# A change to a kernel

A Trainium2 kernel in raw Bass for eight cores. Each change is traced through the code before it is run; then its result is given, and at the end why.

## The reference

~~~python
import jax, jax.numpy as jnp
from jax import lax
D_MODEL = 1024
BATCH = 8
SEQ = 4096
DEPTH = 4
GRID_W = 64
CTX_LEN = 256
D_FF = 2752
N_MOD = 9
EPS = 1e-6
D_FOURIER = D_MODEL // 2
FOURIER_CH = 128
FOURIER_GROUPS = D_FOURIER // FOURIER_CH
D_SGU = D_MODEL // 2
SGU_CH = 128
SGU_GROUPS = D_SGU // SGU_CH
CHUNK = 128
HEAD_DIM = 128
N_HEADS = D_MODEL // HEAD_DIM
N_KV_HEADS = 2
GROUP = N_HEADS // N_KV_HEADS
ROPE_AXIS_DIM = HEAD_DIM // 2
ROPE_THETA = 10000.0
Q_BLOCK = 128
def rms_norm(x, g):
    xf = x.astype(jnp.float32)
    y = xf * lax.rsqrt(jnp.mean(jnp.square(xf), axis=-1, keepdims=True) + EPS)
    return (y * g.astype(jnp.float32)).astype(x.dtype)
def adaln(cvec, w_mod, b_mod):
    m = jax.nn.silu(cvec) @ w_mod + b_mod
    m = m.reshape(m.shape[0], 1, N_MOD, D_MODEL)
    return [m[:, :, i] for i in range(N_MOD)]
def modulated_norm(x, g, shift, scale):
    return rms_norm(x, g) * (1 + scale) + shift
def swiglu(h, w_gu, w_down):
    gate, up = jnp.split(h @ w_gu, 2, axis=-1)
    return (jax.nn.silu(gate) * up) @ w_down
def ffn_half_step(x, mods, g, w_gu, w_down):
    shift, scale, gate = mods
    return x + 0.5 * gate * swiglu(modulated_norm(x, g, shift, scale), w_gu, w_down)
def fourier_mix(a):
    b_, n, _ = a.shape
    a4 = a.reshape(b_, n, FOURIER_GROUPS, FOURIER_CH).astype(jnp.float32)
    f = jnp.fft.fftn(a4, axes=(1, 3), norm="ortho").real
    return f.reshape(b_, n, D_FOURIER).astype(a.dtype)
def chunk_sgu(u, v, g_v, w_s, b_s):
    b_, n, _ = v.shape
    vh = rms_norm(v.reshape(b_, n, SGU_GROUPS, SGU_CH), g_v)
    vc = vh.reshape(b_, n // CHUNK, CHUNK, SGU_GROUPS, SGU_CH)
    mixed = jnp.einsum('hpq,bcqhd->bcphd', w_s, vc) + b_s.T[None, None, :, :, None]
    return u * mixed.reshape(b_, n, D_SGU)
def fourier_sgu_mixer(h, w_in, g_v, w_s, b_s, w_out):
    a, uv = jnp.split(h @ w_in, [D_FOURIER], axis=-1)
    u, v = jnp.split(jax.nn.gelu(uv), 2, axis=-1)
    out = jnp.concatenate([fourier_mix(a), chunk_sgu(u, v, g_v, w_s, b_s)], axis=-1)
    return out @ w_out
def axial_angles(rows):
    row = jnp.repeat(jnp.arange(rows, dtype=jnp.float32), GRID_W)
    col = jnp.tile(jnp.arange(GRID_W, dtype=jnp.float32), rows)
    inv_freq = ROPE_THETA ** (-jnp.arange(0, ROPE_AXIS_DIM, 2, dtype=jnp.float32) / ROPE_AXIS_DIM)
    return row[:, None] * inv_freq, col[:, None] * inv_freq
def rotate(x, ang):
    full = jnp.concatenate([ang, ang], axis=-1)[:, None, :]
    cos = jnp.cos(full).astype(x.dtype)
    sin = jnp.sin(full).astype(x.dtype)
    x1, x2 = jnp.split(x, 2, axis=-1)
    return x * cos + jnp.concatenate([-x2, x1], axis=-1) * sin
def axial_rope(x, ang_row, ang_col):
    xr, xc = jnp.split(x, 2, axis=-1)
    return jnp.concatenate([rotate(xr, ang_row), rotate(xc, ang_col)], axis=-1)
def project_kv(kv, g_k):
    b_, n, _ = kv.shape
    k, v = jnp.split(kv, 2, axis=-1)
    k = rms_norm(k.reshape(b_, n, N_KV_HEADS, HEAD_DIM), g_k)
    return k, v.reshape(b_, n, N_KV_HEADS, HEAD_DIM)
def project_q(q, g_q):
    b_, n, _ = q.shape
    return rms_norm(q.reshape(b_, n, N_HEADS, HEAD_DIM), g_q)
def gqa_attend(q, k, v):
    b_, nq = q.shape[:2]
    qg = q.reshape(b_, nq, N_KV_HEADS, GROUP, HEAD_DIM)
    s = jnp.einsum('bqkgd,bskd->bkgqs', qg, k, preferred_element_type=jnp.float32) * (HEAD_DIM ** -0.5)
    p = jax.nn.softmax(s, axis=-1).astype(v.dtype)
    o = jnp.einsum('bkgqs,bskd->bqkgd', p, v)
    return o.reshape(b_, nq, N_HEADS * HEAD_DIM)
def blocked_attention(q, k_all, v_all):
    b_, n = q.shape[:2]
    n_blk = n // Q_BLOCK
    qb = jnp.moveaxis(q.reshape(b_, n_blk, Q_BLOCK, N_HEADS, HEAD_DIM), 1, 0)
    o = lax.map(lambda qblk: gqa_attend(qblk, k_all, v_all), qb)
    return jnp.moveaxis(o, 0, 1).reshape(b_, n, N_HEADS * HEAD_DIM)
def setup_inputs(seed: int = 0) -> dict:
    key = jax.random.key(seed)
    ks = jax.random.split(key, 24)
    n_even = (DEPTH + 1) // 2
    n_odd = DEPTH // 2
    def nrm(k, shape, fan_in, s=1.0):
        return s * jax.random.normal(k, shape, jnp.float32) * (fan_in ** -0.5)
    def gain(k, shape):
        return 1.0 + 0.05 * jax.random.normal(k, shape, jnp.float32)
    return {
        "x": jax.random.normal(ks[0], (BATCH, SEQ, D_MODEL), jnp.float32),
        "c": jax.random.normal(ks[1], (BATCH, D_MODEL), jnp.float32),
        "ctx": jax.random.normal(ks[2], (BATCH, CTX_LEN, D_MODEL), jnp.float32),
        "c_ctx": jax.random.normal(ks[3], (D_MODEL,), jnp.float32),
        "w_mod": nrm(ks[4], (DEPTH, D_MODEL, N_MOD * D_MODEL), D_MODEL, 0.5),
        "b_mod": 0.02 * jax.random.normal(ks[5], (DEPTH, N_MOD * D_MODEL), jnp.float32),
        "g_ffn1": gain(ks[6], (DEPTH, D_MODEL)),
        "w_ffn1_gu": nrm(ks[7], (DEPTH, D_MODEL, 2 * D_FF), D_MODEL),
        "w_ffn1_down": nrm(ks[8], (DEPTH, D_FF, D_MODEL), D_FF),
        "g_mix": gain(ks[9], (DEPTH, D_MODEL)),
        "g_ffn2": gain(ks[10], (DEPTH, D_MODEL)),
        "w_ffn2_gu": nrm(ks[11], (DEPTH, D_MODEL, 2 * D_FF), D_MODEL),
        "w_ffn2_down": nrm(ks[12], (DEPTH, D_FF, D_MODEL), D_FF),
        "g_final": gain(ks[13], (D_MODEL,)),
        "w_in_ab": nrm(ks[14], (n_even, D_MODEL, D_FOURIER + 2 * D_SGU), D_MODEL),
        "g_v": gain(ks[15], (n_even, SGU_GROUPS, SGU_CH)),
        "w_s": nrm(ks[16], (n_even, SGU_GROUPS, CHUNK, CHUNK), CHUNK, 0.5),
        "b_s": 1.0 + 0.02 * jax.random.normal(ks[17], (n_even, SGU_GROUPS, CHUNK), jnp.float32),
        "w_out_ab": nrm(ks[18], (n_even, D_FOURIER + D_SGU, D_MODEL), D_FOURIER + D_SGU),
        "w_qkv": nrm(ks[19], (n_odd, D_MODEL, (N_HEADS + 2 * N_KV_HEADS) * HEAD_DIM), D_MODEL),
        "g_q": gain(ks[20], (n_odd, HEAD_DIM)),
        "g_k": gain(ks[21], (n_odd, HEAD_DIM)),
        "w_o": nrm(ks[22], (n_odd, N_HEADS * HEAD_DIM, D_MODEL), N_HEADS * HEAD_DIM),
    }
def reference(x, c, ctx, c_ctx, w_mod, b_mod, g_ffn1, w_ffn1_gu, w_ffn1_down, g_mix,
              g_ffn2, w_ffn2_gu, w_ffn2_down, g_final, w_in_ab, g_v, w_s, b_s, w_out_ab,
              w_qkv, g_q, g_k, w_o):
    n_tok = x.shape[1]
    ROWS = n_tok // GRID_W
    ang_row, ang_col = axial_angles(ROWS)
    q_cols = N_HEADS * HEAD_DIM
    for l in range(DEPTH):
        last = l == DEPTH - 1
        even = l % 2 == 0
        j = l // 2
        mx = adaln(c, w_mod[l], b_mod[l])
        mc = adaln(c_ctx[None], w_mod[l], b_mod[l])
        ctx_live = (not last) or (not even)
        x = ffn_half_step(x, mx[0:3], g_ffn1[l], w_ffn1_gu[l], w_ffn1_down[l])
        if ctx_live:
            ctx = ffn_half_step(ctx, mc[0:3], g_ffn1[l], w_ffn1_gu[l], w_ffn1_down[l])
        hx = modulated_norm(x, g_mix[l], mx[3], mx[4])
        if even:
            out_x = fourier_sgu_mixer(hx, w_in_ab[j], g_v[j], w_s[j], b_s[j], w_out_ab[j])
            if not last:
                hc = modulated_norm(ctx, g_mix[l], mc[3], mc[4])
                out_c = fourier_sgu_mixer(hc, w_in_ab[j], g_v[j], w_s[j], b_s[j], w_out_ab[j])
        else:
            hc = modulated_norm(ctx, g_mix[l], mc[3], mc[4])
            qkv_x = hx @ w_qkv[j]
            q_x = axial_rope(project_q(qkv_x[..., :q_cols], g_q[j]), ang_row, ang_col)
            k_x, v_x = project_kv(qkv_x[..., q_cols:], g_k[j])
            k_x = axial_rope(k_x, ang_row, ang_col)
            if last:
                k_c, v_c = project_kv(hc @ w_qkv[j][:, q_cols:], g_k[j])
            else:
                qkv_c = hc @ w_qkv[j]
                k_c, v_c = project_kv(qkv_c[..., q_cols:], g_k[j])
                q_c = project_q(qkv_c[..., :q_cols], g_q[j])
                out_c = gqa_attend(q_c, k_c, v_c) @ w_o[j]
            k_all = jnp.concatenate([k_x, k_c], axis=1)
            v_all = jnp.concatenate([v_x, v_c], axis=1)
            out_x = blocked_attention(q_x, k_all, v_all) @ w_o[j]
        x = x + mx[5] * out_x
        x = ffn_half_step(x, mx[6:9], g_ffn2[l], w_ffn2_gu[l], w_ffn2_down[l])
        if not last:
            ctx = ctx + mc[5] * out_c
            ctx = ffn_half_step(ctx, mc[6:9], g_ffn2[l], w_ffn2_gu[l], w_ffn2_down[l])
    return rms_norm(x, g_final)
~~~

## The kernel

This version passes the check below. Parts that the changes do not touch are left out, as marked.

~~~python
import numpy as np
from contextlib import ExitStack
import ml_dtypes
import concourse.bass as bass
import concourse.mybir as mybir
from concourse.bass_utils import run_bass_kernel_spmd
F32 = mybir.dt.float32
BF16 = mybir.dt.bfloat16
AF = mybir.ActivationFunctionType
ALU = mybir.AluOpType
AX = mybir.AxisListType
D = 1024
# ... lines 13 to 15 left out
KC = 8
# ... lines 17 to 19 left out
HD = 128
NH = 8
NKV = 2
class Res:
    __slots__ = ("w", "r")
    def __init__(self):
        self.w = None
        self.r = {}
def mkres(n):
    return [Res() for _ in range(n)]
# ... lines 30 to 33 left out
class Prog:
    def __init__(self, nc, es):
        self.nc = nc
        self.es = es
        self.eng = {}
        for name, e in (("pe", nc.tensor), ("act", nc.scalar), ("dve", nc.vector),
                        ("pool", nc.gpsimd), ("sp", nc.sync)):
            sem = es.enter_context(nc.semaphore("s_" + name))
            self.eng[name] = dict(e=e, sem=sem, cnt=0, seen={})
# ... lines 43 to 45 left out
    def chan(self, kind="sp"):
        lst = self.ch_kind.setdefault(kind, [])
        idx = self.ch_kidx.get(kind, 0)
        if idx == len(lst):
            sem = self.es.enter_context(self.nc.semaphore("c%s%d" % (kind, idx)))
            c = Chan(sem)
            lst.append(c)
            self.pool_ch.append(c)
        self.ch_kidx[kind] = idx + 1
        return lst[idx]
# ... lines 56 to 65 left out
    def _deps(self, en, reads, writes):
        evs = {}
        def add(ev):
# ... lines 69 to 73 left out
        for r in reads:
            add(r.w)
        for r in writes:
            add(r.w)
            for ev in r.r.values():
                add(ev)
# ... lines 80 to 89 left out
    def op(self, en, fn, reads=(), writes=()):
        self._deps(en, reads, writes)
        E = self.eng[en]
        ins = fn(E["e"])
        E["cnt"] += 1
        ins.then_inc(E["sem"], 1)
        ev = (E["sem"], E["cnt"], en)
        self._commit(ev, reads, writes)
        return ev
    def dma(self, en, ch, out, in_, reads=(), writes=()):
        self._deps(en, reads, writes)
        E = self.eng[en]
        ins = E["e"].dma_start(out=out, in_=in_)
        ch.cnt += 16
        ins.then_inc(ch.sem, 16)
        ev = (ch.sem, ch.cnt, None)
        self._commit(ev, reads, writes)
        return ev
    def barrier(self):
        sp = self.eng["sp"]
        for name, E in self.eng.items():
            if name != "sp" and E["cnt"] > 0:
                self._wait("sp", (E["sem"], E["cnt"], name))
        for c in self.pool_ch:
            if c.cnt:
                self._wait("sp", (c.sem, c.cnt, None))
        sp["cnt"] += 1
        sp["e"].sem_inc(sp["sem"], 1)
        ev = (sp["sem"], sp["cnt"], "sp")
        for name in self.eng:
            if name != "sp":
# ... lines 121 to 129 left out
class Seq:
    def __init__(self, ap, T, s, nt):
        self.ap = ap
        self.T = T
        self.s = s
        self.nt = nt
        self.ntiles = T // nt
        self.res = mkres(self.ntiles)
    def tile_ap(self, i, c0=0, c1=KC):
        return self.ap[c0 * 128:c1 * 128, i * self.nt:(i + 1) * self.nt].rearrange(
            "(k p) t -> p k t", p=128)
_UID = [0]
SKIP = set()
def sb(es, nc, name, shape, dt):
    _UID[0] += 1
    return es.enter_context(nc.sbuf_tensor("%s_%d" % (name, _UID[0]), shape, dt))
def prologue(P, g):
    nc = P.nc
    L = g.L
    R_c = Res()
    P.op("dve", lambda e: e.memset(g.ones_dm[:, :], 1.0 / D), writes=[R_c])
# ... lines 151 to 157 stand in the diff
    P.dma("sp", ch, g.dftc_f[:, :, :], g.d_dftc.rearrange("a p n -> p a n"), writes=[R_c])
    P.op("dve", lambda e: e.tensor_copy(out=g.rotm[:, :], in_=g.rotm_f[:, :]), reads=[R_c], writes=[R_c])
    P.op("dve", lambda e: e.tensor_copy(out=g.dftc[:, :, :], in_=g.dftc_f[:, :, :]), reads=[R_c], writes=[R_c])
    with ExitStack() as es:
        crow = sb(es, nc, "crow", [1, 2, D], F32)
        grow = sb(es, nc, "grow", [1, 3 * L + 1, D], F32)
        qkrow = sb(es, nc, "qkrow", [1, 4, HD], F32)
        brow = sb(es, nc, "brow", [1, NMOD * D], F32)
        R_brow = Res()
        ch_b = P.chan()
        sc = sb(es, nc, "sc", [128, KC, 2], F32)
        NP = 9
        PW = NMOD * D // NP
        wm = [sb(es, nc, "wm%d" % i, [128, KC, PW], BF16) for i in range(2)]
        scb = sb(es, nc, "scb", [128, KC, 2], BF16)
        R_rows = Res()
        ch2 = P.chan()
        P.dma("sp", ch2, crow[0:1, 0, :], g.d_c[0:1, :], writes=[R_rows])
        P.dma("sp", ch2, crow[0:1, 1, :], g.d_cctx[0:1, :], writes=[R_rows])
        for n, dt_ in enumerate((g.d_gffn1, g.d_gmix, g.d_gffn2)):
            P.dma("sp", ch2, grow[0:1, n * L:(n + 1) * L, :], dt_[0:1, :, :], writes=[R_rows])
        P.dma("sp", ch2, grow[0:1, 3 * L, :], g.d_gfinal[0:1, :], writes=[R_rows])
        n_odd = max(L // 2, 1)
        P.op("dve", lambda e: e.memset(qkrow[0:1, :, :], 1.0), writes=[R_rows])
        P.dma("sp", ch2, qkrow[0:1, 0:n_odd, :], g.d_gq[0:1, :, :], writes=[R_rows])
        P.dma("sp", ch2, qkrow[0:1, 2:2 + n_odd, :], g.d_gk[0:1, :, :], writes=[R_rows])
        ps = g.ps
        Rp = g.Rps
        for k in range(KC):
            for s in range(2):
                P.op("pe", lambda e, k=k, s=s: e.matmul(ps[0][:, 2 * k + s:2 * k + s + 1],
                                                       lhsT=crow[0:1, s, k * 128:(k + 1) * 128],
                                                       rhs=g.one11[0:1, 0:1], start=True, stop=True),
                     reads=[R_rows, R_c], writes=[Rp[0]])
        R_sc = Res()
# ... lines 193 to 196 left out
        for n in range(ng):
            for k in range(KC):
                P.op("pe", lambda e, n=n, k=k: e.matmul(ps[1][:, n * KC + k:n * KC + k + 1],
                                                       lhsT=grow[0:1, n, k * 128:(k + 1) * 128],
                                                       rhs=g.one11[0:1, 0:1], start=True, stop=True),
                     reads=[R_rows, R_c], writes=[Rp[1]])
        for n in range(4):
            P.op("pe", lambda e, n=n: e.matmul(ps[1][:, ng * KC + n:ng * KC + n + 1],
                                               lhsT=qkrow[0:1, n, :], rhs=g.one11[0:1, 0:1],
                                               start=True, stop=True),
                 reads=[R_rows, R_c], writes=[Rp[1]])
        P.op("dve", lambda e: e.tensor_copy(out=g.gT[:, :, :].rearrange("p n k -> p (n k)"),
                                            in_=ps[1][:, 0:ng * KC]), reads=[Rp[1]], writes=[g.R_mods])
        P.op("dve", lambda e: e.tensor_copy(out=g.gqk[:, 0:4], in_=ps[1][:, ng * KC:ng * KC + 4]),
             reads=[Rp[1]], writes=[g.R_mods])
        P.op("dve", lambda e: e.tensor_scalar(out=g.gqk[:, 4:6], in0=g.gqk[:, 0:2], scalar1=float(HD) ** -0.5,
                                              scalar2=None, op0=ALU.mult), reads=[g.R_mods], writes=[g.R_mods])
        R_wm = mkres(2)
        chw = [P.chan("pool"), P.chan("pool")]
        pi = 0
        for l in range(L):
            P.dma("sp", ch_b, brow[0:1, :], g.d_bmod[0:1, l, :], writes=[R_brow])
            for pc in range(NP):
                slot = pi % 2
                P.dma("pool", chw[slot], wm[slot][:, :, :],
                      g.d_wmod[l, :, pc * PW:(pc + 1) * PW].rearrange("(k p) n -> p k n", p=128),
                      writes=[R_wm[slot]])
                bank = 2 + slot
                for cc in range(PW // 128):
                    gc = pc * (PW // 128) + cc
                    for k in range(KC):
                        P.op("pe", lambda e, k=k, cc=cc, slot=slot, bank=bank: e.matmul(
                            ps[bank][:, 2 * cc:2 * cc + 2], lhsT=wm[slot][:, k, cc * 128:(cc + 1) * 128],
                            rhs=scb[:, k, :], start=(k == 0), stop=False),
                            reads=[R_wm[slot], R_sc], writes=[Rp[bank]])
                    P.op("pe", lambda e, cc=cc, gc=gc, l=l, bank=bank: e.matmul(
                        ps[bank][:, 2 * cc:2 * cc + 2], lhsT=brow[0:1, gc * 128:(gc + 1) * 128],
                        rhs=g.one11[0:1, 0:2], start=False, stop=True),
                        reads=[R_brow, R_c], writes=[Rp[bank]])
                nch = PW // 128
                P.op("dve", lambda e, l=l, pc=pc, bank=bank, nch=nch: e.tensor_copy(
                    out=g.mods[:, l, pc * nch:(pc + 1) * nch, :].rearrange("p c s -> p (c s)"),
                    in_=ps[bank][:, 0:2 * nch]), reads=[Rp[bank]], writes=[g.R_mods])
                pi += 1
        for l in range(L):
            for n in range(3):
                sh_i, sc_i, gt_i = 3 * n, 3 * n + 1, 3 * n + 2
                P.op("dve", lambda e, l=l, n=n, sc_i=sc_i: e.tensor_scalar(
                    out=g.GS[:, l, n, :, :], in0=g.mods[:, l, sc_i * KC:(sc_i + 1) * KC, :], scalar1=1.0,
                    scalar2=None, op0=ALU.add), reads=[g.R_mods], writes=[g.R_mods])
                P.op("dve", lambda e, l=l, n=n: e.tensor_tensor(
                    out=g.GS[:, l, n, :, :], in0=g.GS[:, l, n, :, :],
                    in1=g.gT[:, n * L + l, :].unsqueeze(2).broadcast_to([128, KC, 2]), op=ALU.mult),
                    reads=[g.R_mods], writes=[g.R_mods])
                P.op("dve", lambda e, l=l, n=n, gt_i=gt_i: e.tensor_scalar(
                    out=g.GT[:, l, n, :, :], in0=g.mods[:, l, gt_i * KC:(gt_i + 1) * KC, :],
                    scalar1=(1.0 if n == 1 else 0.5), scalar2=None, op0=ALU.mult),
                    reads=[g.R_mods], writes=[g.R_mods])
# ... lines 255 to 258 left out
def to_feature_major(P, g, src, seq):
    nc = P.nc
    with ExitStack() as es:
        xin = [sb(es, nc, "xin%d" % i, [128, D], F32) for i in range(3)]
        xo = [sb(es, nc, "xo%d" % i, [128, KC, 512], F32) for i in range(2)]
        R_in = mkres(3)
        R_o = mkres(2)
        ch_in = [P.chan() for _ in range(3)]
        ch_o = [P.chan() for _ in range(2)]
        nq = seq.nt // 128
        cnt = 0
        for i in range(seq.ntiles):
            so = i % 2
            for q in range(nq):
# ... lines 273 to 275 left out
                P.dma("sp", ch_in[si], xin[si][:, :], src[r0:r0 + 128, :], writes=[R_in[si]])
# ... lines 277 to 288 left out
            P.dma("sp", ch_o[so], seq.tile_ap(i), xo[so][:, :, :seq.nt], reads=[R_o[so]], writes=[seq.res[i]])
# ... lines 290 to 325 left out
def final_phase(P, g, seq, dst):
    nc = P.nc
    L = g.L
    with ExitStack() as es:
        xt = [sb(es, nc, "fxt%d" % i, [128, KC, 512], F32) for i in range(2)]
        R_x = [mkres(KC) for _ in range(2)]
# ... lines 332 to 342 left out
        nt = seq.nt
        oc = 0
        for i in range(seq.ntiles):
# ... lines 346 to 348 left out
            P.dma("sp", ch_x[sx], xt[sx][:, :, :nt], seq.tile_ap(i), reads=[seq.res[i]], writes=R_x[sx])
# ... lines 350 to 354 left out
            for qq in range(nt // 256):
                so = oc % 2
# ... lines 357 to 378 left out
def ffn_phase(P, g, jobs):
# ... lines 380 to 390 left out
    for jb, (l_, n_, _, _, supers) in enumerate(jobs):
# ... lines 392 to 398 left out
    NS = len(sup_idx)
    with ExitStack() as es:
# ... lines 401 to 403 left out
        xt = [sb(es, nc, "f_xt%d" % i, [128, KC, 512], F32) for i in range(3)]
# ... lines 405 to 409 left out
        R_x = [mkres(KC) for _ in range(3)]
# ... lines 411 to 414 left out
        ch_st = [P.chan() for _ in range(3)]
# ... lines 416 to 418 left out
        def load_group(jb, gidx, slot):
            l_, n_, d_wgu, d_wdown, _ = jobs[jb]
# ... lines 421 to 426 left out
        def load_wdown(jb, qs=(0, 1, 2, 3)):
            l_, n_, d_wgu, d_wdown, _ = jobs[jb]
# ... lines 429 to 434 left out
        def load(t):
            seq, ti, jj, jb = tiles[t]
            s3 = t % 3
            P.dma("sp", ch_x[s3], xt[s3][:, :, :seq.nt], seq.tile_ap(ti), reads=[seq.res[ti]], writes=R_x[s3])
        def norm(t):
            seq, ti, jj, jb = tiles[t]
            s3 = t % 3
            emit_modnorm(P, g, jobs[jb][0], jobs[jb][1], seq.s, xt[s3], R_x[s3], seq.nt, hT, jj * 512, R_h[jj], W)
        def store(t):
            seq, ti, jj, jb = tiles[t]
            s3 = t % 3
            P.dma("sp", ch_st[s3], seq.tile_ap(ti), xt[s3][:, :, :seq.nt], reads=R_x[s3], writes=[seq.res[ti]])
        def phaseA(t, slot, a0, a1):
            seq, ti, jj, jb = tiles[t]
# ... lines 449 to 471 left out
        def phaseB(t, hook=None):
            seq, ti, jj, jb = tiles[t]
# ... lines 474 to 477 left out
            for dch in range(KC):
                ob = 5 + (st["ocnt"] % 2)
# ... lines 480 to 498 left out
        for si, (jb, ids) in enumerate(sup_idx):
            nxt = sup_idx[si + 1][1] if si + 1 < NS else []
            for gidx in range(NG):
                slot = st["gi"] % 2
# ... lines 503 to 542 left out
def even_mixer(P, g, l, seqs):
    nc = P.nc
    j = l // 2
    with ExitStack() as es:
# ... lines 547 to 566 left out
        for seq in seqs:
            T = seq.T
            nt = seq.nt
            ntk = T // 128
            with ExitStack() as es2:
# ... lines 572 to 575 left out
                with ExitStack() as es3:
# ... lines 577 to 598 left out
                        P.dma("sp", ch_x1, xt1[:, :, :nt], seq.tile_ap(ti), reads=[seq.res[ti]], writes=R_x1)
# ... lines 600 to 667 left out
                    pend = None
                    cc = 0
                    for ti in range(seq.ntiles):
                        m1_u(ti)
                        for q in range(nq):
# ... lines 673 to 677 left out
                            else:
                                if pend is not None:
                                    m1_sgu(*pend)
                                pend = (ti, q, c)
# ... lines 682 to 687 left out
                with ExitStack() as es3:
                    xt = [sb(es3, nc, "e_xt%d" % i, [128, KC, 512], F32) for i in range(2)]
                    R_x = [mkres(KC) for _ in range(2)]
                    ch_x = [P.chan(), P.chan()]
                    ch_st = [P.chan(), P.chan()]
# ... lines 693 to 706 left out
                    for b in range(nblk):
                        sx = b % 2
                        P.dma("sp", ch_x[sx], xt[sx][:, :, :NB], seq.tile_ap(b), reads=[seq.res[b]], writes=R_x[sx])
# ... lines 710 to 731 left out
                        for dch in range(KC):
                            ob = 4 + dch % 2
# ... lines 734 to 743 left out
                            P.op("dve", lambda e, ob=ob, dch=dch, sx=sx: e.scalar_tensor_tensor(
                                out=xt[sx][:, dch, :NB], in0=g.ps[ob][:, :NB], scalar=g.GT[:, l, 1, dch, seq.s:seq.s + 1],
                                in1=xt[sx][:, dch, :NB], op0=ALU.mult, op1=ALU.add),
                                reads=[g.Rps[ob], R_x[sx][dch], g.R_mods], writes=[R_x[sx][dch]])
                        P.dma("sp", ch_st[sx], seq.tile_ap(b), xt[sx][:, :, :NB], reads=R_x[sx], writes=[seq.res[b]])
                P.barrier()
def odd_mixer(P, g, l, seqx, seqc, last):
    nc = P.nc
    j = l // 2
    T = seqx.T
    TK = T + TC
    nkt = TK // 128
    ntx = seqx.ntiles
    with ExitStack() as es:
        kT = sb(es, nc, "o_kT", [128, NKV, TK], BF16)
        vtok = sb(es, nc, "o_v", [128, nkt, NKV * HD], BF16)
        qT = sb(es, nc, "o_qT", [128, NH, TK], BF16)
        R_k = [mkres(ntx + 1) for _ in range(NKV)]
        R_v = mkres(nkt)
        R_q = [mkres(ntx + 1) for _ in range(NH)]
        with ExitStack() as es2:
            wqkv = sb(es2, nc, "o_wqkv", [128, KC, 1536], BF16)
            R_wq = Res()
            chw = P.chan("pool")
            P.dma("pool", chw, wqkv[:, :, :], g.d_wqkv[j, :, :].rearrange("(k p) n -> p k n", p=128), writes=[R_wq])
            xt = sb(es2, nc, "o_xt", [128, KC, 512], F32)
            R_x = mkres(KC)
            ch_x = P.chan()
            hT = sb(es2, nc, "o_hT", [128, KC, 512], BF16)
            R_h = mkres(KC)
            W = alloc_norm_work(es2, nc, 0)
            cs_t = [sb(es2, nc, "o_cs%d" % i, [128, 2, 512], F32) for i in range(2)]
            R_cs = mkres(2)
            ch_cs = [P.chan(), P.chan()]
            t1f = [sb(es2, nc, "o_t1f%d" % i, [128, 512], F32) for i in range(2)]
            t1b = [sb(es2, nc, "o_t1b%d" % i, [128, 512], BF16) for i in range(2)]
            hsq = [sb(es2, nc, "o_hsq%d" % i, [128, 512], BF16) for i in range(2)]
            hsd = [sb(es2, nc, "o_hsd%d" % i, [128, 512], F32) for i in range(2)]
            hrs = [sb(es2, nc, "o_hrs%d" % i, [128, 512], F32) for i in range(2)]
            ta = [sb(es2, nc, "o_ta%d" % i, [128, 512], F32) for i in range(2)]
            tb = [sb(es2, nc, "o_tb%d" % i, [128, 512], F32) for i in range(2)]
            R_t1f, R_t1b, R_hsq, R_hsd, R_hrs, R_ta, R_tb = (mkres(2) for _ in range(7))
            state = dict(hc=0)
            def head_proj(wc0, nt):
                hs = state["hc"] % 2
                state["hc"] += 1
# ... lines 790 to 795 left out
            def head_finish(gcol, hs, nt, rope, sx, dst_ap, Rdst):
# ... lines 797 to 799 left out
                P.op("act", lambda e: e.activation(out=t1f[hs][:, :nt], in_=g.ps[bank][:, :nt], func=AF.Identity,
                                                   scale=g.gqk[:, gcol:gcol + 1]),
                     reads=[g.Rps[bank], g.R_mods], writes=[R_t1f[hs]])
                if rope:
                    P.op("act", lambda e: e.activation(out=t1b[hs][:, :nt], in_=g.ps[bank][:, :nt], func=AF.Identity,
                                                       scale=g.gqk[:, gcol:gcol + 1]),
                         reads=[g.Rps[bank], g.R_mods], writes=[R_t1b[hs]])
# ... lines 807 to 813 left out
                P.op("act", lambda e: e.activation(out=hsd[hs][:, :nt], in_=g.ps[sbank][:, :nt], func=AF.Ln,
                                                   bias=g.eps_t[:, 0:1], scale=1.0),
                     reads=[g.Rps[sbank]], writes=[R_hsd[hs]])
                P.op("act", lambda e: e.activation(out=hrs[hs][:, :nt], in_=hsd[hs][:, :nt], func=AF.Exp, scale=-0.5),
                     reads=[R_hsd[hs]], writes=[R_hrs[hs]])
                if rope:
                    P.op("pool", lambda e: e.tensor_tensor(out=ta[hs][:, :nt], in0=t1f[hs][:, :nt],
                                                           in1=cs_t[sx][:, 0, :nt], op=ALU.mult),
                         reads=[R_t1f[hs], R_cs[sx]], writes=[R_ta[hs]])
                    P.op("dve", lambda e: e.tensor_tensor(out=tb[hs][:, :nt], in0=g.ps[rbank][:, :nt],
                                                          in1=cs_t[sx][:, 1, :nt], op=ALU.mult),
                         reads=[g.Rps[rbank], R_cs[sx]], writes=[R_tb[hs]])
                    P.op("pool", lambda e: e.tensor_tensor(out=ta[hs][:, :nt], in0=ta[hs][:, :nt], in1=tb[hs][:, :nt],
                                                           op=ALU.add), reads=[R_ta[hs], R_tb[hs]], writes=[R_ta[hs]])
                    P.op("dve", lambda e: e.tensor_tensor(out=dst_ap, in0=ta[hs][:, :nt], in1=hrs[hs][:, :nt],
                                                          op=ALU.mult), reads=[R_ta[hs], R_hrs[hs]], writes=[Rdst])
                else:
                    P.op("dve", lambda e: e.tensor_tensor(out=dst_ap, in0=t1f[hs][:, :nt], in1=hrs[hs][:, :nt],
                                                          op=ALU.mult), reads=[R_t1f[hs], R_hrs[hs]], writes=[Rdst])
            tiles = [(seqx, ti) for ti in range(ntx)] + [(seqc, 0)]
            for idx, (seq, ti) in enumerate(tiles):
                nt = seq.nt
                sx = idx % 2
                col0 = ti * nt if seq.s == 0 else T
                rope = seq.s == 0
                P.dma("sp", ch_x, xt[:, :, :nt], seq.tile_ap(ti), reads=[seq.res[ti]], writes=R_x)
                if rope:
                    P.dma("sp", ch_cs[sx], cs_t[sx][:, :, :nt],
                          g.d_rope[:, :, col0:col0 + nt].rearrange("a p n -> p a n"), writes=[R_cs[sx]])
                emit_modnorm(P, g, l, 1, seq.s, xt, R_x, nt, hT, 0, R_h, W)
                for q in range(nt // 128):
                    tk = col0 // 128 + q
# ... lines 846 to 849 left out
                    P.op("act", lambda e, tk=tk: e.copy(out=vtok[:, tk, :], in_=g.ps[1][:, 0:256]),
                         reads=[g.Rps[1]], writes=[R_v[tk]])
                hl = [(1024 + h * 128, 2 + j, kT[:, h, col0:col0 + nt], R_k[h][idx]) for h in range(NKV)]
                if not (last and seq.s == 1):
                    hl += [(h * 128, 4 + j, qT[:, h, col0:col0 + nt], R_q[h][idx]) for h in range(NH)]
                hs_next = head_proj(hl[0][0], nt)
                for hi, (wc0, gcol, dst_ap, Rdst) in enumerate(hl):
                    hs = hs_next
                    if hi + 1 < len(hl):
                        hs_next = head_proj(hl[hi + 1][0], nt)
                    head_finish(gcol, hs, nt, rope, sx, dst_ap, Rdst)
        P.barrier()
        with ExitStack() as es2:
            wo = sb(es2, nc, "o_wo", [128, KC, D], BF16)
            R_wo = Res()
            chw_o = P.chan("pool")
            P.dma("pool", chw_o, wo[:, :, :], g.d_wo[j, :, :].rearrange("(k p) n -> p k n", p=128), writes=[R_wo])
            xt = [sb(es2, nc, "o_xt%d" % i, [128, KC, 512], F32) for i in range(2)]
# ... lines 868 to 989 stand in the diff
    g = G()
    g.L = L
    n_even = (L + 1) // 2
    n_odd = max(L // 2, 1)
    def din(name, shape, dt=F32):
        return nc.dram_tensor(name, shape, dt, kind="ExternalInput").ap()
    g.d_x = din("x", [T, D])
    g.d_ctx = din("ctx", [TC, D])
    g.d_c = din("c", [1, D])
    g.d_cctx = din("c_ctx", [1, D])
    g.d_wmod = din("w_mod", [L, D, NMOD * D])
    g.d_bmod = din("b_mod", [1, L, NMOD * D])
    g.d_gffn1 = din("g_ffn1", [1, L, D])
# ... lines 1003 to 1015 left out
    g.d_gq = din("g_q", [1, n_odd, HD])
    g.d_gk = din("g_k", [1, n_odd, HD])
    g.d_wo = din("w_o", [n_odd, D, D])
    g.d_ident = din("k_ident", [128, 128])
    g.d_rot = din("k_rot", [128, 128])
    g.d_dftc = din("k_dftc", [2, 128, 128])
    g.d_dftx = din("k_dftx", [2, T, T], BF16)
    g.d_dftctx = din("k_dftctx", [2, TC, TC], BF16)
    g.d_rope = din("k_rope", [2, 128, T])
    y = nc.dram_tensor("y", [T, D], F32, kind="ExternalOutput").ap()
    xT = nc.dram_tensor("xT_scr", [D, T], F32).ap()
    cT = nc.dram_tensor("cT_scr", [D, TC], F32).ap()
    if debug_stream:
        dbg_x = nc.dram_tensor("dbg_x", [D, T], F32, kind="ExternalOutput").ap()
# ... lines 1030 to 1036 stand in the diff
        g.ones_dm = sb(es, nc, "ones_dm", [128, 128], BF16)
# ... lines 1038 to 1044 stand in the diff
        g.rotm = sb(es, nc, "rotm", [128, 128], BF16)
        g.dftc_f = sb(es, nc, "dftc_f", [128, 2, 128], F32)
        g.dftc = sb(es, nc, "dftc", [128, 2, 128], BF16)
        g.mods = sb(es, nc, "mods", [128, L, NMOD * KC, 2], F32)
        g.gT = sb(es, nc, "gT", [128, 3 * L + 1, KC], F32)
        g.gqk = sb(es, nc, "gqk", [128, 8], F32)
        g.GS = sb(es, nc, "GS", [128, L, 3, KC, 2], F32)
        g.GT = sb(es, nc, "GT", [128, L, 3, KC, 2], F32)
        P.op("dve", lambda e: e.memset(g.eps_t[:, :], EPS), writes=[g.R_mods])
        seqx = Seq(xT, T, 0, 512)
        seqc = Seq(cT, TC, 1, 256)
        prologue(P, g)
        to_feature_major(P, g, g.d_x, seqx)
        to_feature_major(P, g, g.d_ctx, seqc)
        ffn_phase(P, g, [(0, 0, g.d_wgu1, g.d_wd1, make_supers(seqx, seqc))])
        for l in range(L):
            last = l == L - 1
            even = l % 2 == 0
            if even:
                if "even" not in SKIP:
                    even_mixer(P, g, l, [seqx] if (last or "evenctx" in SKIP) else [seqx, seqc])
            else:
                if "odd" not in SKIP:
                    odd_mixer(P, g, l, seqx, seqc, last)
            jobs = [(l, 2, g.d_wgu2, g.d_wd2, make_supers(seqx, None if last else seqc))]
            if not last:
                jobs.append((l + 1, 0, g.d_wgu1, g.d_wd1, make_supers(seqx, seqc)))
            ffn_phase(P, g, jobs)
        if debug_stream:
            chd = P.chan()
            P.dma("sp", chd, dbg_x[:, :], xT[:, :], reads=seqx.res, writes=[g.R_out])
            P.dma("sp", chd, dbg_c[:, :], cT[:, :], reads=seqc.res, writes=[g.R_out])
        final_phase(P, g, seqx, y)
    return nc
def host_constants(T):
# ... lines 1080 to 1083 left out
    for base in (0, 64):
        for jj in range(32):
            rot[base + jj + 32, base + jj] = -1.0
            rot[base + jj, base + jj + 32] = 1.0
    k["k_rot"] = rot
    def dft(n, scale):
        idx = np.arange(n, dtype=np.int64)
        m = (idx[:, None] * idx[None, :]) % n
        ang = 2.0 * np.pi * m.astype(np.float64) / n
# ... lines 1093 to 1095 left out
    cx, sx = dft(T, T ** -0.5)
# ... lines 1097 to 1100 left out
    rows = T // GRID_W
# ... lines 1102 to 1107 left out
    k["k_rope"] = np.stack([np.cos(full).T, np.sin(full).T]).astype(np.float32)
    return k
_CACHE = {}
def make_in_maps(inputs, T, L, B):
# ... lines 1112 to 1142 left out
    shared.update(host_constants(T))
# ... lines 1144 to 1147 left out
    for b in range(B):
        m = dict(shared)
# ... lines 1150 to 1152 left out
        maps.append(m)
    return maps
def kernel(**inputs):
    x = np.asarray(inputs["x"])
    B, T, _ = x.shape
    L = 4
    key = (T, L)
    if key not in _CACHE:
        _CACHE[key] = build_program(T, L)
    nc = _CACHE[key]
    maps = make_in_maps(inputs, T, L, B)
    res = run_bass_kernel_spmd(nc, maps, core_ids=list(range(B)))
    out = np.stack([np.asarray(res.results[b]["y"], dtype=np.float32) for b in range(B)], axis=0)
    return out
~~~

## The check

Each version is built for the chip and then run in the instruction-level simulator with its race detector on. The run must end, and the outputs must be finite and agree with the reference within bounds. A version can fail by a data race, a semaphore race, a deadlock, NaN or inf, wrong values, a read of memory that it has not written, or a refusal by the build. The simulator fills memory that was never written with NaN and refuses most reads of bytes that still belong to an earlier tile.

## Change 1, to the kernel above

~~~diff
--- before.py
+++ after.py
@@ -151,7 +151,9 @@
     P.op("dve", lambda e: e.memset(g.ones_hd[:, :], 1.0 / HD), writes=[R_c])
     P.op("dve", lambda e: e.memset(g.ones_1[:, :], 1.0), writes=[R_c])
     P.op("dve", lambda e: e.memset(g.one11[:, :], 1.0), writes=[R_c])
-    P.op("dve", lambda e: e.memset(g.ones_f[:, :], 1.0), writes=[R_c])
+    P.op("dve", lambda e: e.memset(g.ones_b[:, :], 1.0), writes=[R_c])
+    P.op("dve", lambda e: e.memset(g.ones_q[:, :], 0.0), writes=[R_c])
+    P.op("dve", lambda e: e.memset(g.ones_q[:, 0:1], 1.0), writes=[R_c])
     ch = P.chan()
     P.dma("sp", ch, g.ident[:, :], g.d_ident[:, :], writes=[R_c])
     P.dma("sp", ch, g.rotm_f[:, :], g.d_rot[:, :], writes=[R_c])
@@ -868,122 +870,183 @@
             R_x = [mkres(KC) for _ in range(2)]
             ch_x = [P.chan(), P.chan()]
             ch_st = [P.chan(), P.chan()]
-            pT = [sb(es2, nc, "o_pT%d" % i, [128, 2, 512], BF16) for i in range(3)]
-            R_p = [mkres(2) for _ in range(3)]
+            NPT = 6
+            pT = [sb(es2, nc, "o_pT%d" % i, [128, 2, 512], BF16) for i in range(NPT)]
+            R_p = mkres(NPT)
             acc = [sb(es2, nc, "o_acc%d" % i, [128, 2, 512], F32) for i in range(2)]
             R_acc = mkres(2)
+            tot = sb(es2, nc, "o_tot", [128, 512], F32)
+            thi = sb(es2, nc, "o_thi", [128, 512], BF16)
+            tlo = sb(es2, nc, "o_tlo", [128, 512], BF16)
+            R_tot, R_thi, R_tlo = Res(), Res(), Res()
             oT = [sb(es2, nc, "o_oT%d" % i, [128, NH, 512], BF16) for i in range(2)]
             R_o = [mkres(NH) for _ in range(2)]
             lden = sb(es2, nc, "o_lden", [128, 512], F32)
             rden = sb(es2, nc, "o_rden", [128, 512], F32)
             R_lden, R_rden = Res(), Res()
-            state = dict(pc=0, hcnt=0)
-            pend_head = []
-            pend_proj = []
             qtiles = [(seqx, ti) for ti in range(ntx)] + ([] if last else [(seqc, 0)])
-            if "oddA2" in SKIP:
-                qtiles = []
+            DEN = 7
+            PROJ = 0
             def load_x(idx):
                 seq, ti = qtiles[idx]
                 sx = idx % 2
                 P.dma("sp", ch_x[sx], xt[sx][:, :, :seq.nt], seq.tile_ap(ti), reads=[seq.res[ti]], writes=R_x[sx])
-            def finish_head(h, a, nt, obank, dbank, so):
-                P.op("dve", lambda e: e.tensor_tensor(out=acc[a][:, 0, :nt], in0=acc[a][:, 0, :nt], in1=acc[a][:, 1, :nt],
-                                                      op=ALU.add), reads=[R_acc[a]], writes=[R_acc[a]])
-                P.op("pe", lambda e: e.matmul(g.ps[dbank][:, :nt], lhsT=g.ones_f[:, :], rhs=acc[a][:, 0, :nt],
-                                              start=True, stop=True), reads=[R_acc[a]], writes=[g.Rps[dbank]])
-                P.op("act", lambda e: e.activation(out=lden[:, :nt], in_=g.ps[dbank][:, :nt], func=AF.Ln),
-                     reads=[g.Rps[dbank]], writes=[R_lden])
+            steps = []
+            for idx, (seq, ti) in enumerate(qtiles):
+                kts = list(range(nkt)) if seq.s == 0 else list(range(T // 128, nkt))
+                npair = len(kts) // 2
+                npe = 6 if npair > 6 else 0
+                for h in range(NH):
+                    for pi in range(npair):
+                        steps.append((idx, h, pi, npair, npe, kts[2 * pi], kts[2 * pi + 1]))
+            def kres(kt):
+                return (kt * 128 // seqx.nt) if kt * 128 < T else ntx
+            def sbanks(s):
+                b0 = 1 + 2 * (s % 2)
+                return b0, b0 + 1
+            def emit_scores(s):
+                idx, h, pi, npair, npe, ka, kb = steps[s]
+                seq, ti = qtiles[idx]
+                nt = seq.nt
+                kvh = h // (NH // NKV)
+                col0 = ti * nt if seq.s == 0 else T
+                qidx = ti if seq.s == 0 else ntx
+                for bank, kt in zip(sbanks(s), (ka, kb)):
+                    P.op("pe", lambda e: e.matmul(
+                        g.ps[bank][:, :nt], lhsT=kT[:, kvh, kt * 128:(kt + 1) * 128], rhs=qT[:, h, col0:col0 + nt],
+                        start=True, stop=True), reads=[R_k[kvh][kres(kt)], R_q[h][qidx]], writes=[g.Rps[bank]])
+            def emit_exp(s):
+                nt = qtiles[steps[s][0]][0].nt
+                b0, b1 = sbanks(s)
+                P.op("act", lambda e: e.activation(out=pT[s % NPT][:, :, :nt], in_=g.psum[:, b0:b1 + 1, :nt], func=AF.Exp),
+                     reads=[g.Rps[b0], g.Rps[b1]], writes=[R_p[s % NPT]])
+            def emit_pv(s, hc):
+                idx, h, pi, npair, npe, ka, kb = steps[s]
+                nt = qtiles[idx][0].nt
+                kvh = h // (NH // NKV)
+                ob = 5 + hc % 2
+                for half, kt in enumerate((ka, kb)):
+                    P.op("pe", lambda e: e.matmul(
+                        g.ps[ob][:, :nt], lhsT=vtok[:, kt, kvh * 128:(kvh + 1) * 128], rhs=pT[s % NPT][:, half, :nt],
+                        start=(pi == 0 and half == 0), stop=(pi == npair - 1 and half == 1)),
+                        reads=[R_v[kt], R_p[s % NPT]], writes=[g.Rps[ob]])
+            def emit_acc(s, hc):
+                idx, h, pi, npair, npe, ka, kb = steps[s]
+                nt = qtiles[idx][0].nt
+                a = hc % 2
+                if pi == 0:
+                    P.op("dve", lambda e: e.tensor_copy(out=acc[a][:, :, :nt], in_=pT[s % NPT][:, :, :nt]),
+                         reads=[R_p[s % NPT]], writes=[R_acc[a]])
+                else:
+                    P.op("dve", lambda e: e.tensor_tensor(out=acc[a][:, :, :nt], in0=acc[a][:, :, :nt],
+                                                          in1=pT[s % NPT][:, :, :nt], op=ALU.add),
+                         reads=[R_p[s % NPT], R_acc[a]], writes=[R_acc[a]])
+            def emit_den(s):
+                idx, h, pi, npair, npe, ka, kb = steps[s]
+                nt = qtiles[idx][0].nt
+                first = npair - npe
+                for ss, pp in ((s - 1, pi - 1), (s, pi)):
+                    for half in range(2):
+                        gq = ((pp - first) % 2) * 2 + half
+                        P.op("pe", lambda e: e.matmul(
+                            g.ps[DEN][32 * gq:32 * gq + 32, :nt], lhsT=g.ones_q[:, :], rhs=pT[ss % NPT][:, half, :nt],
+                            start=(pp < first + 2), stop=(pp >= npair - 2)),
+                            reads=[R_p[ss % NPT]], writes=[g.Rps[DEN]])
+            def finish_head(hc, idx, h, npe):
+                nt = qtiles[idx][0].nt
+                a = hc % 2
+                ob = 5 + hc % 2
+                so = idx % 2
+                P.op("dve", lambda e: e.tensor_tensor(out=tot[:, :nt], in0=acc[a][:, 0, :nt], in1=acc[a][:, 1, :nt],
+                                                      op=ALU.add), reads=[R_acc[a]], writes=[R_tot])
+                if npe:
+                    P.op("dve", lambda e: e.tensor_tensor(out=tot[:, :nt], in0=g.ps[DEN][:, :nt], in1=tot[:, :nt],
+                                                          op=ALU.add), reads=[R_tot, g.Rps[DEN]], writes=[R_tot])
+                P.op("dve", lambda e: e.tensor_copy(out=thi[:, :nt], in_=tot[:, :nt]), reads=[R_tot], writes=[R_thi])
+                P.op("dve", lambda e: e.tensor_tensor(out=tlo[:, :nt], in0=tot[:, :nt], in1=thi[:, :nt], op=ALU.subtract),
+                     reads=[R_tot, R_thi], writes=[R_tlo])
+            def finish_head2(hc, idx, h):
+                nt = qtiles[idx][0].nt
+                ob = 5 + hc % 2
+                so = idx % 2
+                P.op("pe", lambda e: e.matmul(g.ps[DEN][:, :nt], lhsT=g.ones_b[:, :], rhs=thi[:, :nt],
+                                              start=True, stop=False), reads=[R_thi], writes=[g.Rps[DEN]])
+                P.op("pe", lambda e: e.matmul(g.ps[DEN][:, :nt], lhsT=g.ones_b[:, :], rhs=tlo[:, :nt],
+                                              start=False, stop=True), reads=[R_tlo], writes=[g.Rps[DEN]])
+                P.op("act", lambda e: e.activation(out=lden[:, :nt], in_=g.ps[DEN][:, :nt], func=AF.Ln),
+                     reads=[g.Rps[DEN]], writes=[R_lden])
                 P.op("act", lambda e: e.activation(out=rden[:, :nt], in_=lden[:, :nt], func=AF.Exp, scale=-1.0),
                      reads=[R_lden], writes=[R_rden])
-                P.op("dve", lambda e: e.tensor_tensor(out=oT[so][:, h, :nt], in0=g.ps[obank][:, :nt], in1=rden[:, :nt],
-                                                      op=ALU.mult), reads=[g.Rps[obank], R_rden], writes=[R_o[so][h]])
-            def out_proj(idx):
+                P.op("dve", lambda e: e.tensor_tensor(out=oT[so][:, h, :nt], in0=g.ps[ob][:, :nt], in1=rden[:, :nt],
+                                                      op=ALU.mult), reads=[g.Rps[ob], R_rden], writes=[R_o[so][h]])
+            def proj_mm(idx, dch, k0, k1):
+                seq, ti = qtiles[idx]
+                nt = seq.nt
+                so = idx % 2
+                for k in range(k0, k1):
+                    P.op("pe", lambda e: e.matmul(
+                        g.ps[PROJ][:, :nt], lhsT=wo[:, k, dch * 128:(dch + 1) * 128], rhs=oT[so][:, k, :nt],
+                        start=(k == 0), stop=(k == KC - 1)), reads=[R_wo, R_o[so][k]], writes=[g.Rps[PROJ]])
+            def proj_out(idx, dch):
                 seq, ti = qtiles[idx]
                 nt = seq.nt
                 sx = idx % 2
-                so = idx % 2
+                P.op("dve", lambda e: e.scalar_tensor_tensor(
+                    out=xt[sx][:, dch, :nt], in0=g.ps[PROJ][:, :nt], scalar=g.GT[:, l, 1, dch, seq.s:seq.s + 1],
+                    in1=xt[sx][:, dch, :nt], op0=ALU.mult, op1=ALU.add),
+                    reads=[g.Rps[PROJ], R_x[sx][dch], g.R_mods], writes=[R_x[sx][dch]])
+                if dch == KC - 1:
+                    P.dma("sp", ch_st[sx], seq.tile_ap(ti), xt[sx][:, :, :nt], reads=R_x[sx], writes=[seq.res[ti]])
+                    if idx + 2 < len(qtiles):
+                        load_x(idx + 2)
+            pend = []
+            def proj_thunks(idx):
                 for dch in range(KC):
-                    ob = 0 if dch % 2 == 0 else 7
-                    for k in range(KC):
-                        P.op("pe", lambda e, k=k: e.matmul(
-                            g.ps[ob][:, :nt], lhsT=wo[:, k, dch * 128:(dch + 1) * 128], rhs=oT[so][:, k, :nt],
-                            start=(k == 0), stop=(k == KC - 1)), reads=[R_wo, R_o[so][k]], writes=[g.Rps[ob]])
-                    P.op("dve", lambda e: e.scalar_tensor_tensor(
-                        out=xt[sx][:, dch, :nt], in0=g.ps[ob][:, :nt], scalar=g.GT[:, l, 1, dch, seq.s:seq.s + 1],
-                        in1=xt[sx][:, dch, :nt], op0=ALU.mult, op1=ALU.add),
-                        reads=[g.Rps[ob], R_x[sx][dch], g.R_mods], writes=[R_x[sx][dch]])
-                P.dma("sp", ch_st[sx], seq.tile_ap(ti), xt[sx][:, :, :nt], reads=R_x[sx], writes=[seq.res[ti]])
-            if qtiles:
-                load_x(0)
-            for idx, (seq, ti) in enumerate(qtiles):
-                nt = seq.nt
-                so = idx % 2
-                col0 = ti * nt if seq.s == 0 else T
-                qidx = ti if seq.s == 0 else ntx
-                next_loaded = False
-                ktiles = list(range(nkt)) if seq.s == 0 else list(range(T // 128, nkt))
-                nk = len(ktiles)
-                for h in range(NH):
-                    kvh = h // (NH // NKV)
-                    hc = state["hcnt"]
-                    state["hcnt"] += 1
-                    obank, dbank = 4 + hc % 2, 6
-                    a = hc % 2
-                    base = state["pc"]
-                    def emit_scores(ki):
-                        kt = ktiles[ki]
-                        gk = base + ki
-                        sb_ = 1 + gk % 3
-                        kidx = (kt * 128 // seqx.nt) if kt * 128 < T else ntx
-                        P.op("pe", lambda e: e.matmul(
-                            g.ps[sb_][:, :nt], lhsT=kT[:, kvh, kt * 128:(kt + 1) * 128], rhs=qT[:, h, col0:col0 + nt],
-                            start=True, stop=True), reads=[R_k[kvh][kidx], R_q[h][qidx]], writes=[g.Rps[sb_]])
-                    emit_scores(0)
-                    if nk > 1:
-                        emit_scores(1)
-                    for ki, kt in enumerate(ktiles):
-                        gk = base + ki
-                        sb_ = 1 + gk % 3
-                        slot, half = (gk // 2) % 3, gk % 2
-                        if ki + 2 < nk:
-                            emit_scores(ki + 2)
-                        P.op("act", lambda e: e.activation(out=pT[slot][:, half, :nt], in_=g.ps[sb_][:, :nt], func=AF.Exp),
-                             reads=[g.Rps[sb_]], writes=[R_p[slot][half]])
-                        P.op("pe", lambda e: e.matmul(
-                            g.ps[obank][:, :nt], lhsT=vtok[:, kt, kvh * 128:(kvh + 1) * 128], rhs=pT[slot][:, half, :nt],
-                            start=(ki == 0), stop=(ki == nk - 1)), reads=[R_v[kt], R_p[slot][half]], writes=[g.Rps[obank]])
-                        if half == 1:
-                            if ki == 1:
-                                P.op("dve", lambda e: e.tensor_copy(out=acc[a][:, :, :nt], in_=pT[slot][:, :, :nt]),
-                                     reads=R_p[slot], writes=[R_acc[a]])
-                            else:
-                                P.op("dve", lambda e: e.tensor_tensor(out=acc[a][:, :, :nt], in0=acc[a][:, :, :nt],
-                                                                      in1=pT[slot][:, :, :nt], op=ALU.add),
-                                     reads=R_p[slot] + [R_acc[a]], writes=[R_acc[a]])
-                        if ki == 5:
-                            while pend_head:
-                                finish_head(*pend_head.pop(0))
-                        if ki == 11 and h == 0:
-                            while pend_proj:
-                                out_proj(pend_proj.pop(0))
-                            if idx + 1 < len(qtiles):
-                                load_x(idx + 1)
-                                next_loaded = True
-                    state["pc"] += nk
-                    pend_head.append((h, a, nt, obank, dbank, so))
-                    if nk <= 5:
-                        while pend_head:
-                            finish_head(*pend_head.pop(0))
-                while pend_proj:
-                    out_proj(pend_proj.pop(0))
-                if idx + 1 < len(qtiles) and not next_loaded:
-                    load_x(idx + 1)
-                pend_proj.append(idx)
-            while pend_head:
-                finish_head(*pend_head.pop(0))
-            while pend_proj:
-                out_proj(pend_proj.pop(0))
+                    pend.append(lambda dch=dch: proj_mm(idx, dch, 0, 3))
+                    pend.append(lambda dch=dch: proj_mm(idx, dch, 3, 6))
+                    pend.append(lambda dch=dch: (proj_mm(idx, dch, 6, 8), proj_out(idx, dch)))
+            load_x(0)
+            load_x(1)
+            NS = len(steps)
+            emit_scores(0)
+            emit_scores(1)
+            hc = -1
+            fin = []
+            for s in range(NS):
+                idx, h, pi, npair, npe, ka, kb = steps[s]
+                if pi == 0:
+                    hc += 1
+                emit_exp(s)
+                if s + 2 < NS:
+                    emit_scores(s + 2)
+                emit_pv(s, hc)
+                if pi < npair - npe:
+                    emit_acc(s, hc)
+                elif (pi - (npair - npe)) % 2 == 1:
+                    emit_den(s)
+                while fin and fin[0][0] <= s:
+                    fin.pop(0)[1]()
+                if pend and (npair < 6 or pi >= 4):
+                    if pi % 3 == 1 or len(pend) > 4 * (NH - h) or npair < 6:
+                        pend.pop(0)()
+                if pi == npair - 1:
+                    while fin:
+                        fin.pop(0)[1]()
+                    finish_head(hc, idx, h, npe)
+                    lag = 2 if npair > 6 else 0
+                    fin.append((s + lag, lambda hc=hc, idx=idx, h=h: finish_head2(hc, idx, h)))
+                    if npair <= 6:
+                        while fin:
+                            fin.pop(0)[1]()
+                    if h == NH - 1:
+                        fin.append((s + lag, lambda idx=idx: proj_thunks(idx)))
+                if npair <= 6 and h == NH - 1 and pi == npair - 1:
+                    while fin:
+                        fin.pop(0)[1]()
+            while fin:
+                fin.pop(0)[1]()
+            while pend:
+                pend.pop(0)()
         P.barrier()
 def build_program(T, L=4, debug_stream=False):
     nc = bass.Bass("TRN2", target_bir_lowering=False)
@@ -1030,7 +1093,8 @@
         dbg_c = nc.dram_tensor("dbg_c", [D, TC], F32, kind="ExternalOutput").ap()
     with ExitStack() as es:
         P = Prog(nc, es)
-        g.ps = [es.enter_context(nc.psum_tensor("ps%d" % i, [128, 512], F32)) for i in range(8)]
+        g.psum = es.enter_context(nc.psum_tensor("ps", [128, 8, 512], F32))
+        g.ps = [g.psum[:, i, :] for i in range(8)]
         g.Rps = mkres(8)
         g.R_out = Res()
         g.R_mods = Res()
@@ -1038,7 +1102,8 @@
         g.ones_hd = sb(es, nc, "ones_hd", [128, 128], BF16)
         g.ones_1 = sb(es, nc, "ones_1", [128, 128], BF16)
         g.one11 = sb(es, nc, "one11", [1, 2], F32)
-        g.ones_f = sb(es, nc, "ones_f", [128, 128], F32)
+        g.ones_b = sb(es, nc, "ones_b", [128, 128], BF16)
+        g.ones_q = sb(es, nc, "ones_q", [128, 32], BF16)
         g.eps_t = sb(es, nc, "eps_t", [128, 1], F32)
         g.ident = sb(es, nc, "ident", [128, 128], F32)
         g.rotm_f = sb(es, nc, "rotm_f", [128, 128], F32)
~~~

### Trace

1. The hunks in order.
 - Prologue: the `ones_f` memset goes. `ones_b` is filled with 1, `ones_q` with 0, then its column 0 with 1.
 - `odd_mixer` buffers: six `pT` slots with one `Res` each; new `tot`, `thi`, `tlo`; constants `DEN = 7` and `PROJ = 0`.
 - `odd_mixer` loop: rewritten over `steps`. Scores use banks 1-2 and 3-4, outputs 5-6, the denominator 7, the projection 0. Late work goes through `fin` and `pend`.
 - `build_program`: one PSUM tensor `[128, 8, 512]` with `g.ps[i]` as views; `ones_b` `[128,128]` and `ones_q` `[128,32]`, both BF16.

2. PSUM layout. 512 fp32 is 2048 B, so view i is exactly bank i, and eight views make 16 KiB. `g.Rps` still has one resource per bank. The exp reads `g.psum[:, b0:b1 + 1, :nt]`, shape `[128, 2, nt]`, for b0 = 1 or 3, and lists both resources. ScalarE may read PSUM, and the Trainium skill's "Advanced Engine Details and Errata" says one instruction may read several banks. Input and output shapes agree, both at nt = 512 and at 256.

3. Constants. Do the two `ones_q` memsets stay ordered? Both are DVE ops writing `R_c`, emitted full first, column second; `_deps` adds `r.w` for the second. The filter in `add` is left out, so whether that becomes a wait is not shown. Readers of `ones_b` and `ones_q` omit `R_c`, but they run only after the mixer's `P.barrier()` between its two halves, where SP waits on the DVE count and others follow SP. The only printed use of `ones_f` was in the removed `finish_head`.

4. Trips at T = 4096. TK = 4352, nkt = 34, so image tiles have npair = 17, npe = 6, first = 11. The context tile at l = 1 has kts = [32, 33], npair = 1, npe = 0. Key tile 31 maps to resource 31*128//512 = 7; tiles 32 and 33 map to ntx = 8. `load_x(1)` needs two query tiles: ntx = 8 gives that even when `last`.

5. Scores and exp. Steps 0 and 1 fill banks 1-2 and 3-4. At s = 0 the exp of 1-2 is emitted, then `emit_scores(2)` writes 1-2 and waits for the readers recorded in `Rps[1]`, `Rps[2]`. The last trips skip through `s + 2 < NS`. Step 6 overwrites `pT[0]`; the PV, acc and den reads of step 0 were emitted at s = 0 or 1 and are recorded in `R_p[0]`, so the exp waits on them. No unguarded reuse appears.

6. Which pairs enter the denominator? Pairs 0..10 go to `acc`, starting with a copy at pi = 0. `emit_den` fires for pi - 11 odd: pi = 12, 14, 16, covering 11-12, 13-14, 15-16. Each of the 17 pairs is counted once. gq is 0, 1 for the first of each duo and 2, 3 for the second.
 Start is set for pp < 13, so once per quadrant; stop is set for pp >= 15. Every quadrant gets three matmuls.

7. Could four open groups in bank 7 clear each other? Output partitions are 0-31, 32-63, 64-95, 96-127. The Trainium skill's PSUM page says a first matmul clears bits over the bank times the quadrants written, and groups in different quadrants are independent. The quadrant starts therefore do not disturb each other. Contraction is over 128 rows, M = 32. Are these tiles legal, the one at 96 included? The skill's TensorE page lists 0/32/64/96 as output starts selecting the column tile. All use one row position, so the row-tile collision does not arise. Whether the builder derives the column position by itself is unseen.

8. Denominator value. `ones_q` column 0 puts the key-partition sum in row 32*gq; its other columns write zeros in the other 31 rows. So all 128 partitions of bank 7 are written before `tot = DEN + tot`. Then `ones_b` sums `tot` over partitions, which yields acc plus the four partial sums. `thi` is tot rounded to bf16, `tlo` the remainder; their products add in fp32 PSUM, so precision is near the old fp32 path. The DVE add has only one PSUM input.

9. Bank 7 over time. At the end of a head, DVE reads `Rps[DEN]` at pi = 16. `finish_head2` falls due at s + 2, which is pi = 1 of the next head; it writes bank 7 with M = 128 and `Ln` reads it. The next `emit_den` is at pi = 12 and waits on that reader through `Rps[DEN]`. `thi` and `tlo` are consumed before the next `finish_head`, and their resources carry the PE reads. The output bank alternates 5/6 with hc; at pi = 1 of head 1 PV writes 6 while 5 is read. At head 2 PV writes 5 after the recorded DVE read.

10. Image to context. At the first context step the `while fin` drain emits the pending `finish_head2` and then queues the thunks before `finish_head` for the context head. With npe = 0 the read of DEN is skipped, and `acc` was filled by the copy at pi = 0. No stale bank 7 data enters.

11. Projection. `proj_thunks` adds 24 thunks. Pops at pi = 4, 7, 10, 13, 16 give five a head, so they end in the fifth head of the next tile. k runs 0-2, 3-5, 6-7 with start at 0 and stop at 7; nothing else writes bank 0 between. The last thunk stores and calls `load_x(idx + 2)` into the same `xt` slot, whose write waits for the store recorded in `R_x`. Tile 7's thunks remain partly queued in the context steps, yet the queue is in order and the tail loop drains it. `oT[0]` is rewritten by tile 2 only after tile 0's reads were emitted.

12. Cycles and semaphores. Each wait names an event of an earlier emitted instruction, so the queues cannot form a circle. A channel's next load follows the store of that slot, which follows the DVE ops that waited for the earlier load; its increments are ordered.

13. Space, second half, bytes per partition: kT 17408, vtok 17408, qT 69632, wo 16384, xt 32768, pT 12288, acc 8192, tot 2048, thi and tlo 2048, oT 16384, lden and rden 4096. Sum 198656. Printed globals: ones and small constants 844 with `ones_b` and `ones_q` 320 of them counted beside `ones_dm`, `ones_hd`, `ones_1`.
 
14. Correction of that last figure: 768 + 8 + 256 + 64 + 4 = 1100. Then ident, rotm_f, rotm 1280; dftc_f and dftc 1536; mods 2304; gT 416; gqk 32; GS and GT 1536. Globals 8204, total 206860 against about 212,800. It leaves about 6,000 B, enough for slight padding.

15. Weighing. No ordering, value or space fault came out. The riskiest new access is the four-quadrant accumulation in bank 7, closed by one start per quadrant and `writes=[g.Rps[DEN]]`. What remains is a possible build refusal of the output slice at partition 96. The forecast is a pass.

Verdict before the run: it passes the check (chance of passing: 80 in 100).

### Result

The version passed the check. It also gave the right result on a Trainium2 chip.

## Why change 1 passed

A near version gave wrong values:

~~~text
output 0 (8, 4096, 1024): relative error 1.192e-01 (under 2e-2 is asked for); farthest at (1, 3646, 640): 4.916277885437012 for -1.6598140001296997
~~~

From that version to this one:

~~~diff
--- before.py
+++ after.py
@@ -1031,4 +1031,6 @@
                         pend.pop(0)()
                 if pi == npair - 1:
+                    while fin:
+                        fin.pop(0)[1]()
                     finish_head(hc, idx, h, npe)
                     lag = 2 if npair > 6 else 0
~~~

The fragile place is the step from the last image query tile to the context tile in layer 1. `tot`, `thi` and `tlo` exist once each. An image head fills them in `finish_head`, and `finish_head2` is queued at `s + lag` with lag 2. Between image heads that falls at pi = 1, long before the next `finish_head` at pi = 16. A context head has npair = 1, so its `finish_head` comes at s + 1, when `fin[0][0] <= s` is still false. The `while fin:` drain just before `finish_head(hc, idx, h, npe)` emits the pending matmuls on `thi` and `tlo` first.

The near version lacks exactly those two lines. There the context head overwrites columns 0 to 255 of both tiles, and the later `finish_head2` divides image head 7 of tile 7 by a sum over 256 keys instead of 4352. `_deps` orders accesses as they are emitted, so every wait is met and finite wrong values result, with no race. The reported farthest token, 3646, is column 62 of tile 7, inside the overwritten half; later layers likely spread the error. The deciding rule comes from the code: resources protect emission order, so a deferred reader must be emitted before the next writer of its single buffer.

The trace in hindsight. The forecast was right. Step 10 decided it: the drain emits the pending `finish_head2` "before `finish_head` for the context head"; step 9 had followed `thi` and `tlo` for image heads. One slip: step 5 counts "den reads of step 0", but step 0 has pi = 0 and makes none, since `emit_den` starts at pi = 12; slot reuse stays ordered. Step 13's 844 was corrected to 1100 in step 14. Step 3 rested on the left-out `add` and on left-out barrier lines. Step 7's doubt about the output slice at partition 96 is settled by the build, the check and the chip run.

To carry over. When a change defers the reader of a single-slot buffer by a fixed number of steps, check the place where the loop's unit becomes shorter than that lag, and that the reader is emitted before the next write.
